# A change to a kernel

A Trainium2 kernel in raw Bass. Each change is traced through the code before it is run; then its result is given, and at the end why.

## The inputs

From the reference program:

~~~python
D_MODEL = 1024
BATCH = 1
SEQ = 512
DEPTH = 1
EPS = 1e-6
HG_HEADS = 8
HG_DK = 128
HG_DV = D_MODEL // HG_HEADS
HG_KW = HG_HEADS * HG_DK
HG_VW = HG_HEADS * HG_DV
HG_CHUNK = 32
CONV_WIDTH = D_MODEL
CONV_K = 31
IN_SIZES = (HG_KW, HG_KW, HG_VW, HG_VW, CONV_WIDTH, CONV_WIDTH, D_MODEL, D_MODEL)
IN_SPLITS = tuple(int(s) for s in np.cumsum(IN_SIZES)[:-1])
N_IN = sum(IN_SIZES)
PEER_HEADS = 8
PEER_NKEYS = 128
PEER_EXPERTS = PEER_NKEYS * PEER_NKEYS
PEER_DQ = 256
PEER_TOPK = 16
PEER_BLOCK = 128
DEPTH_2 = 2
N_MIXERS = 3
HEAD_DIM = 64
BLOCK = 128
D_FF = 4 * D_MODEL
A_HEADS = D_MODEL // HEAD_DIM
A_GROUPS = ((128, 1, 6), (512, 4, 5), (2048, 16, 5))
B_HEADS = D_MODEL // (2 * HEAD_DIM)
C_HEADS = D_MODEL // HEAD_DIM
C_KV_HEADS = 4
C_GROUP = C_HEADS // C_KV_HEADS
GRID_W = 64
ROPE_THETA = 10000.0
AXIS_ROPE_DIM = HEAD_DIM // 2
NUM_BUCKETS = 32
REL_MAX_DISTANCE = 1024
REL_BIAS_HEADS = A_HEADS
_drawn_inputs = setup_inputs
def setup_inputs(seed=0):
    out = dict(first_inputs(seed))
    for name, value in second_inputs(seed + 1).items():
        if name != "x":
            out[name + "_2"] = value
    return out
def setup_inputs(seed=0):
    import zlib
    import numpy as np
    out = dict(_drawn_inputs(seed))
    spreads = {}
    factors = {'ada_b': 2.876,
     'norm1_g': 6.731,
     'hg_norm_g': 8.0,
     'conv_b': 7.927,
     'conv_ln_g': 8.0,
     'conv_ln_b': 8.0,
     'norm2_g': 6.133,
     'norm_mix_g_2': 4.848,
     'norm_final_g_2': 8.237,
     'b_lambda_2': 4.903,
     'b_subln_g_2': 46.441,
     'norm_mlp_g_2': 3.424}
    for name, (base, spread) in spreads.items():
        noise = np.random.default_rng([zlib.crc32(name.encode()), seed]).standard_normal(out[name].shape)
        drawn = base * np.exp(spread * noise) if base else spread * noise
        out[name] = jnp.asarray(drawn.astype(out[name].dtype))
    for name, factor in factors.items():
        out[name] = (out[name] * factor).astype(out[name].dtype)
    return out
~~~

## The kernel

This version passes the check below. Parts that the changes do not touch are left out, as marked.

~~~python
from contextlib import ExitStack, contextmanager
import numpy as np
import concourse.bass as bass
from concourse import mybir
from concourse.alu_op_type import AluOpType as ALU
P = 128
T = 512
D = 1024
KT = D // P
TT = T // P
EPS = 1e-6
HEADS = 8
# ... lines 13 to 25 left out
BANKS = 4
Q_ADA1, Q_HEADS, Q_GATES, Q_WA, Q_WB, Q_WOUT, Q_WQ, Q_PEER = 0, 2, 6, 14, 15, 16, 17, 19
# ... lines 28 to 30 left out
N_SPLIT = 8 * (Q_END - Q_HEADS) - WHOLE
COLS = {}
# ... lines 33 to 39 left out
RS_NORM = (0, 10, 11, 12, 13, 14, 23, 24)
# ... lines 41 to 54 left out
    def done(self, ins):
        self.mark(ins)
        self.wait()
# ... lines 58 to 66 left out
def build(nc, panels, xT, cols, consts, lmask, keysT, oh, rel, blam, outT, gdram, adram, btab, strips_dram):
# ... lines 68 to 71 left out
    v_, s_, g_, t_ = nc.vector, nc.scalar, nc.gpsimd, nc.tensor
    ctx = ExitStack()
    with ctx:
# ... lines 75 to 83 left out
        ps = ctx.enter_context(nc.psum_tensor("ps", [P, 8, 512], F32))
# ... lines 85 to 89 left out
        sq, sq_r = both("sq", [P, KT, T])
# ... lines 91 to 94 left out
        ones = sb("ones", [P, P])
        act_out = sb("act_out", [P, 1, T])
        rbs = sb("rbs", [35, 16])
        ada = sb("ada", [P, 48])
# ... lines 99 to 139 left out
        soff = view(at + 10240, 2, 6, P)
# ... lines 141 to 169 left out
        vtok = view(8192, TT, D)
# ... lines 171 to 173 left out
        qs = sq[:, 3:5, :]
        ks = sq[:, 5:7, :]
# ... lines 176 to 194 left out
        act_step, dve_step, pool_step = sem("act_step"), sem("dve_step"), sem("pool_step")
        setup = sem("setup")
        sq_ready, u_ready = sem("sq_ready"), sem("u_ready")
# ... lines 198 to 200 left out
        tab_done, tab_sb, tab_dram = sem("tab_done"), sem("tab_sb"), sem("tab_dram")
        lb_sem = sem("lb_sem")
        f_ready, lf_ready, b_ready, ek_ready = sem("f_ready"), sem("lf_ready"), sem("b_ready"), sem("ek_ready")
        off_ready, off_done, soff_ready = sem("off_ready"), sem("off_done"), sem("soff_ready")
# ... lines 205 to 209 left out
        m_ready, lnsq_ready, upre = sem("m_ready"), sem("lnsq_ready"), sem("upre")
        shifted = sem("shifted")
# ... lines 212 to 235 left out
        @block.sync
        def _(sp):
            for j in range(RING):
                sp.dma_start(ring[:, j], panels[j]).then_inc(w_slot[j], 16)
            with sp.Fori(0, 8 * Q_END // RING - 1) as i:
                for j in range(RING):
                    sp.wait_ge(gemm_done, i * RING + (j + 1))
                    sp.dma_start(ring[:, j], panels[i * RING + (RING + j)]).then_inc(w_slot[j], 16)
            sp.wait_ge(u_ready, 72)
            sp.dma_start(outT, sq[:]).then_inc(out_done, 16)
            sp.wait_ge(out_done, 16)
        @block.tensor
        def _(pe):
            not_split = [8 * Q_HEADS]
            def start_panel(q8, j, split, unit=8):
                if unit == 4:
                    pe.wait_ge(lo_ready, q8 * 4 + (j + 1 - not_split[0]))
                    pe.wait_ge(bank_free[j], q8 * 1 + 0)
                    return
                if split:
                    pe.wait_ge(lo_ready, q8 * 8 + (j + 1 - not_split[0]))
                else:
                    pe.wait_ge(w_slot[j % RING], q8 * 32 + 16 * (j // RING + 1))
                if not (isinstance(q8, int) and q8 * 2 + j // BANKS == 0):
                    pe.wait_ge(bank_free[j % BANKS], q8 * 2 + j // BANKS)
            def panel(q8, j, x, n=T, unit=8):
                split = isinstance(x, tuple)
                start_panel(q8, j, split, unit)
                out = ps[:, j % BANKS, 0:n]
                for k in range(KT):
                    if split:
                        wh, wl = (w[:, j % RING, k, :] for w in (high_w, ring_r))
                        xh, xl = (part[:, k, :] for part in x)
                        t_.matmul(out, wh, xh, start=(k == 0), stop=False)
                        t_.matmul(out, wh, xl, start=False, stop=False)
                        last = t_.matmul(out, wl, xh, start=False, stop=(k == KT - 1))
                    else:
                        last = t_.matmul(out, ring[:, j % RING, k, :], x[:, k, 0:n], start=(k == 0), stop=(k == KT - 1))
                last.then_inc(gemm_done, 1)
            def panel_tok(q8, j, x):
                start_panel(q8, j, True)
                for tt in range(TT):
                    out = ps[:, j % BANKS, tt * P:(tt + 1) * P]
                    for k in range(KT):
                        wh, wl = (w[:, j % RING, k, :] for w in (high_w, ring_r))
                        xh, xl = (part[:, k, tt * P:(tt + 1) * P] for part in x)
                        t_.matmul(out, xh, wh, start=(k == 0), stop=False)
                        t_.matmul(out, xl, wh, start=False, stop=False)
                        last = t_.matmul(out, xh, wl, start=False, stop=(k == KT - 1))
                last.then_inc(gemm_done, 1)
            def stat(idx, tiles, ready, at):
                if idx:
                    pe.wait_ge(rs_ms, idx)
                for k, tile in enumerate(tiles):
                    pe.wait_ge(ready, at + k + 1)
                    last = t_.matmul(ps[:, 4, :], ones[:], tile, start=(k == 0), stop=(k == len(tiles) - 1))
                last.then_inc(stat_done, 1)
            def norm(r):
                stat(RS_NORM[r], [sq[:, k, :] for k in range(KT)], sq_ready, KT * r)
                pe.wait_ge(u_ready, KT * (r + (2 if r else 1)))
            pe.wait_ge(c_in, 16 * 6)
            for tab in range(2):
                for half in range(2):
# ... lines 299 to 310 stand in the diff
                pe.wait_ge(off_ready, h * 1 + 1)
                t_.matmul(ps[:, 5, 0:P], koff[:, 0, :], qoff[:, 0, :], start=True, stop=True)
                t_.matmul(ps[:, 5, P:2 * P], koff[:, 2, :], qoff[:, 3, :], start=True, stop=True).then_inc(off_done, 1)
                t_.matmul(ps[:, 6, 0:2 * P], koff[:, 3, :], qoff[:, 1:3, :], start=True, stop=True)
                t_.matmul(ps[:, 6, 2 * P:4 * P], koff[:, 1, :], qoff[:, 1:3, :], start=True, stop=True).then_inc(off_done, 1)
            def head_level(h, hh, n):
                bank = 7 if n % 2 == 0 else 5
                if n == 1:
                    pe.wait_ge(soff_ready, h * 2 + 1)
                elif n >= 2:
                    pe.wait_ge(lvl_evac, h * 8 + n)
                if n < 7:
                    pe.wait_ge(x_ready, h * 7 + (n + 1))
                for tt in range(TT):
                    if n < 7:
                        a = b = sq[:, n, tt * P:(tt + 1) * P]
                    else:
                        a, b = kb[:, hh, tt * P:(tt + 1) * P], qb[:, hh, tt * P:(tt + 1) * P]
                    last = t_.matmul(ps[:, bank, tt * P:(tt + 1) * P], a, b, start=True, stop=True)
                last.then_inc(lvl_done, 1)
            PAIRS = {(0, 1): 0, (2, 3): 1, (0, 2): 2, (0, 3): 3, (1, 2): 4, (1, 3): 5}
            def head_pv(h, hh):
                pe.wait_ge(soff_ready, h * 2 + 2)
                pe.wait_ge(lvl_evac, h * 8 + 9)
                for j in range(TT):
                    for i in range(j + 1):
                        S = sd[:, hh, j, :] if i == j else soff[:, hh, PAIRS[i, j], :]
                        last = t_.matmul(ps[:, 6, j * P:(j + 1) * P], vb[:, hh, i, :], S, start=(i == 0), stop=(i == j))
                last.then_inc(v_free, 1)
            def head_stat(h):
                pe.wait_ge(rs_ms, h * 1 + RS_HEAD)
                pe.wait_ge(osq_ready, h * 1 + 1)
                t_.matmul(ps[:, 4, :], ones[:], osq[:], start=True, stop=True).then_inc(stat_done, 1)
            def head_gemm(q8, j0, n):
                if n == 2:
                    panel_tok(q8, j0 + 2, (uT_r, ulo))
                else:
                    panel(q8, j0 + n, (uT_r, ulo))
            def head_step(h, hh, q8n, jn, nxt=True, before=True):
                if nxt:
                    head_gemm(q8n, jn, 0)
                    head_gemm(q8n, jn, 1)
                head_off(h)
                head_level(h, hh, 0)
                if before:
                    head_stat(h - 1 if isinstance(h, int) else h + (-1))
                head_level(h, hh, 1)
                if nxt:
                    head_gemm(q8n, jn, 2)
                for n in (2, 3, 4):
                    head_level(h, hh, n)
                if nxt:
                    head_gemm(q8n, jn, 3)
                for n in (5, 6, 7):
                    head_level(h, hh, n)
                head_pv(h, hh)
            for n in range(4):
                head_gemm(Q_HEADS, 0, n)
            head_step(0, 0, Q_HEADS, 4, before=False)
            with pe.Fori(0, HEADS // 2 - 1) as i:
                head_step(i * 2 + 1, 1, i + (Q_HEADS + 1), 0)
                head_step(i * 2 + 2, 0, i + (Q_HEADS + 1), 4)
            head_step(7, 1, None, None, nxt=False)
            head_stat(7)
            pe.wait_ge(u_ready, 2 * KT)
# ... lines 376 to 382 left out
            for k in range(KT):
                pe.wait_ge(cv_ready, k + 1)
                last = t_.matmul(ps[:, 5, :], ones[:], cv[:, k, :], start=(k == 0), stop=(k == KT - 1))
            last.then_inc(mean_done, 1)
            pe.wait_ge(in_ready, KT)
            for j in range(KT):
                if j == 4:
                    stat(RS_LN, [sq[:, k, :] for k in range(KT)], lnsq_ready, 0)
# ... lines 391 to 397 left out
            norm(1)
# ... lines 399 to 464 left out
            norm(2)
            def attention(s, r, q_qkv, q_wo):
                a = att[s]
                norm(r)
# ... lines 469 to 507 left out
                def bstat(u):
                    pe.wait_ge(rs_ms, u * 1 + RS_B)
                    pe.wait_ge(bsq_ready, u * 1 + 1)
                    t_.matmul(ps[:, 7, :], ones[:], sq[:, 0, :], start=True, stop=True).then_inc(stat_done, 1)
# ... lines 512 to 527 left out
                    values(7, 1, 0, 14, 0)
                    values(7, 1, 1, 15, 1)
                    pe.wait_ge(al_ready, 1)
                    for g in range(3):
                        for qt in range(TT):
                            last = t_.matmul(ps[:, g, qt * P:(qt + 1) * P], wg[:, g, qt:qt + 1].to_broadcast([P, P]), ident,
                                             start=True, stop=True)
                    last.then_inc(alb_done, 1)
                else:
                    logits(0, 0, 0)
                    logits(0, 0, 1)
                    with pe.Fori(0, 3) as i:
                        logits(i * 2 + 1, 1, 0)
                        logits(i * 2 + 1, 1, 1)
                        values(None, 0, 0, i * 2, 0)
                        bstat(i * 2)
                        logits(i * 2 + 2, 0, 0)
                        logits(i * 2 + 2, 0, 1)
                        values(None, 1, 0, i * 2 + 1, 0)
                        bstat(i * 2 + 1)
                    logits(7, 1, 0)
                    logits(7, 1, 1)
                    values(None, 0, 0, 6, 0)
                    bstat(6)
                    values(None, 1, 0, 7, 0)
                    bstat(7)
                pe.wait_ge(a["oT_ready"], 8)
                for j in range(8):
                    panel(q_wo, j, (uT_r, qT_r))
            attention(0, 3, Q_QKV_A, Q_WO_A)
            norm(4)
            hidden(1, Q_MLP_A, 4)
            attention(1, 5, Q_QKV_B, Q_WO_B)
            norm(6)
            hidden(2, Q_MLP_B, 4)
            norm(7)
        LAST = {1: Q_WOUT, 2: Q_PEER + 31, 4: Q_WO_A, 5: Q_MLP_A + 7, 6: Q_WO_B, 7: Q_MLP_B + 7}
        @block.scalar
        def _(act):
            S = Steps(act, act_step)
            for dst, src in ((cc[:], cols), (cst[:], consts), (ohs, oh), (rbs[:], rel), (lm, lmask),
                             (lam, blam)):
                act.dma_start(dst, src).then_inc(c_in, 16)
            act.dma_start(hT[:], xT).then_inc(x_in, 16)
            def taken(q8, j):
                act.wait_ge(gemm_done, q8 * 8 + (j + 1))
            def high(q8, j):
                if isinstance(q8, int) and 8 * q8 + j >= 8 * Q_END:
                    return
                act.wait_ge(w_slot[j % RING], q8 * 32 + 16 * (j // RING + 1))
                s_.activation(high_w[:, j % RING], ring[:, j % RING], ACT.Copy).then_inc(hi_ready, 1)
            def root(idx):
                act.wait_ge(rs_ms, idx + 1)
                s_.activation(sr[:], ms[:], ACT.Sqrt).then_inc(rs_sqrt, 1)
            def norm(r):
                if r:
                    act.wait_ge(stat_done, RS_NORM[r])
                else:
                    act.wait_ge(x_in, 16)
                for k in range(KT):
                    if r == 3:
                        act.wait_ge(u_ready, KT * 3 + k + 1)
                    elif r:
# ... lines 591 to 606 stand in the diff
            s_.activation(lbt[:, 0:16], lbt[:, 0:16], ACT.Exp).then_inc(lb_sem, 1)
# ... lines 608 to 616 stand in the diff
            def head_out(t):
                act.wait_ge(v_free, t * 1 + 3)
                act.wait_ge(og_ready, t * 1 + 2)
                s_.activation(ob[:], ps[:, 6, :], ACT.Copy).then_inc(o_copied, 1)
                act.wait_ge(o_copied, t * 1 + 2)
                s_.activation(osq[:], ob[:], ACT.Square).then_inc(osq_ready, 1)
            def head_root(t):
                act.wait_ge(rs_ms, t * 1 + (RS_HEAD + 1))
                s_.activation(sr[:], ms[:], ACT.Sqrt).then_inc(rs_sqrt, 1)
            def head(h, hh, q8, ahead, before=True):
                j0 = 4 * hh
                taken(q8, j0)
                act.wait_ge(f_ready, h * 1 + 1)
                act.wait_ge(og_ready, h * 1 + 1)
                s_.activation(eb[:], ps[:, 0, :], ACT.Exp, scale=-1.0).then_inc(bank_free[0], 1)
                taken(q8, j0 + 1)
                s_.activation(qb[:, hh, :], ps[:, 1, :], ACT.Copy).then_inc(bank_free[1], 1)
                taken(q8, j0 + 2)
                s_.activation(vb[:, hh], ps[:, 2, :].rearrange("p (a b) -> p a b", a=TT), ACT.Copy).then_inc(bank_free[2], 1)
                taken(q8, j0 + 3)
                s_.activation(gb[:, hh, :], ps[:, 3, :], ACT.Silu).then_inc(bank_free[3], 1)
                if ahead >= 1:
                    for j in (2, 3):
                        high(q8, j0 + 4 + j)
                act.wait_ge(f_ready, h * 1 + 2)
                s_.activation(lf[:], fb[:], ACT.Ln).then_inc(lf_ready, 1)
                act.wait_ge(b_ready, h * 1 + 1)
                s_.activation(eq[:, P:T], bb[:, P:T], ACT.Exp)
                for n in range(3):
                    s_.activation(ek[:, n * P:(n + 1) * P], bb[:, n * P:(n + 1) * P], ACT.Exp, scale=-1.0,
                                  bias=bb[:, n * P + P - 1:n * P + P])
                s_.activation(small[:, 40:42], bb[:, 2 * P - 1:3 * P:P], ACT.Exp).then_inc(ek_ready, 1)
# ... lines 649 to 655 stand in the diff
                if ahead >= 2:
# ... lines 657 to 666 stand in the diff
                head(i * 2 + 2, 0, i + (Q_HEADS + 1), 2)
            head(5, 1, Q_HEADS + 2, 2)
            head(6, 0, Q_HEADS + 3, 1)
            head(7, 1, Q_HEADS + 3, 0)
            head_out(7)
            head_root(7)
            with act.Fori(0, KT) as i:
                q8 = i + Q_GATES
                taken(q8, 0)
                act.wait_ge(bank_free[1], q8 * 2)
                s_.activation(sg[:, 0, :], ps[:, 0, :], ACT.Sigmoid).then_inc(bank_free[0], 1)
                n = 0
                for j in range(2, 8):
                    taken(q8, j)
                    if j in (3, 5):
                        dst = sga if j == 3 else sgb
                        s_.activation(dst[:, bass.ds(i, 1), :], ps[:, j % BANKS, :], ACT.Sigmoid).then_inc(bank_free[j % BANKS], 1)
                    else:
                        s_.activation(ada[:, bass.ds(i * 4 + (16 + n), 1)], ps[:, j % BANKS, 0:1], ACT.Identity,
                                      bias=cc[:, bass.ds(i * 4 + (COLS["ada_b"] + 16 + n), 1)]).then_inc(bank_free[j % BANKS], 1)
                        n += 1
            for j in range(3):
                high(Q_WA, j)
            act.wait_ge(stat_done, RS_LN)
            for k in range(KT):
                act.wait_ge(xc_ready, k + 1)
                s_.activation(sq[:, k, :], cv[:, k, :], ACT.Square).then_inc(lnsq_ready, 1)
                if k in (3, 5, 7):
                    taken(Q_WA, (k - 3) // 2)
                    high(Q_WA, (k - 3) // 2 + 3)
            for j in range(3, 6):
                if j == 4:
                    root(RS_LN)
                taken(Q_WA, j)
                high(Q_WA, j + 3)
            for j in range(6, 8):
                taken(Q_WA, j)
                high(Q_WA, j + 3)
            for k in range(KT):
                act.wait_ge(cvn_ready, k + 1)
                s_.activation(cv[:, k, :], cv[:, k, :], ACT.Silu, bias=col("ln_b", k)).then_inc(cvs_ready, 1)
            for q in (Q_WB, Q_WOUT):
                for j in range(KT):
                    taken(q, j)
                    high(q, j + 3)
            norm(1)
            for j in range(16):
                taken(Q_WQ, j)
                s_.activation(qpeer[:, j, :], ps[:, j % BANKS, :], ACT.Copy).then_inc(bank_free[j % BANKS], 1)
                high(Q_WQ, j + 3)
            act.dma_start(ky, keysT).then_inc(ky_in, 16)
            act.wait_ge(tab_dram, 16)
            act.dma_start(strips_dram, bass.AP(tensor=btab.tensor, offset=P - 1, ap=[[1024, 2 * A_HEADS], [-1, P], [1, STRIP]]))\
               .then_inc(strips_out, 16)
            for hp in range(16):
                act.wait_ge(sc_done, hp + 1)
                s_.activation(qpeer[:, hp, :], ps[:, hp % 4, :], ACT.Copy).then_inc(sc_sb, 1)
            def early(b4, j):
                act.wait_ge(gemm_done, b4 * 4 + (8 * Q_PEER + j + 1))
                act.wait_ge(a_out, b4 * 64 + (16 * j + 16))
                s_.activation(act_out[:, 0, :], ps[:, j, :], ACT.Gelu).then_inc(bank_free[j], 1)
                k = (j + 3) % RING
                act.wait_ge(w_slot[k], b4 * 16 + (16 * (2 * Q_PEER + (j + 3) // RING) + 16))
                s_.activation(high_w[:, k], ring[:, k], ACT.Copy).then_inc(hi_ready, 1)
# ... lines 731 to 733 left out
            with act.Fori(0, TT) as tt:
# ... lines 735 to 744 left out
                for c in range(4):
                    with act.Fori(0, 4) as i:
                        for par in range(2):
                            act.wait_ge(gmm_done, tt * 32 + i * 2 + (8 * c + par + 3))
                            s_.activation(gbuf[:, :, bass.ds(i * 8 + (32 * c + 4 * par), 4)].rearrange("p i t -> p t i"),
                                          ps[:, 6 + par, :].rearrange("p (a b) -> p a b", a=4), ACT.Copy).then_inc(g_evac, 1)
# ... lines 751 to 768 left out
            def up(s, q, g, par, first=False, fetch=True):
# ... lines 770 to 772 left out
                for j in range(8):
# ... lines 774 to 777 left out
                    high(q, j + 3)
            def down(q):
                for j in range(8):
                    taken(q, j)
                    high(q, j + 3)
# ... lines 783 to 793 left out
            def early_down(q, g, par, more=True):
                act.wait_ge(hid_ready[0], g * 8 + 8)
                gates(g + 2, par)
                for j in range(8):
                    fetch(g + (1 + (j + 4) // 8), (j + 4) % 8) if more or j < 4 else None
                    taken(q, j)
                    high(q, j + 3)
# ... lines 801 to 829 left out
            norm(2)
            def attention(s, r, q_qkv):
                a = att[s]
                norm(r)
                def token_major(j):
                    act.wait_ge(vt_done, 8 * s + j + 1)
                    s_.activation(vtok[:, :, j * P:(j + 1) * P], ps[:, 4 + j % 2, :].rearrange("p (a b) -> p a b", a=TT),
                                  ACT.Copy).then_inc(vt_sb, 1)
                for j in range(24):
                    taken(q_qkv, j)
                    if j < 8:
                        ins = s_.activation(qT[:, j, :], ps[:, j % BANKS, :], ACT.Copy, scale=0.125)
                    elif j < 16:
                        ins = s_.activation(kT[:, j - 8, :], ps[:, j % BANKS, :], ACT.Copy)
                    else:
                        if j >= 18:
                            act.wait_ge(vt_done, 8 * s + j - 17)
                        ins = s_.activation(vf[:, j % 2, :], ps[:, j % BANKS, :], ACT.Copy)
                    ins.then_inc(bank_free[j % BANKS], 1)
                    high(q_qkv, j + 3)
# ... lines 850 to 857 left out
                def exps(n, par, hh, more=True):
                    for qt in range(TT):
                        act.wait_ge(a["nm_ready"], n * 8 + (4 * hh + qt + 1))
                        s_.activation(pb[:, par, hh, qt, :], pb[:, par, hh, qt, :], ACT.Exp, bias=nm[:, hh, qt:qt + 1],
# ... lines 862 to 864 left out
                def values(n, par, hh, u):
                    for qt in range(TT):
                        act.wait_ge(a["tr_done"], u * 4 + (qt + 1))
                        s_.activation(pt[:, hh if s == 0 else par, :, qt * P:(qt + 1) * P],
                                      ps[:, 4 + qt % 2, :].rearrange("p (a b) -> p a b", a=TT), ACT.Copy).then_inc(a["pt_ready"], 1)
                    act.wait_ge(a["av_done"], u * 1 + 1)
                    if s == 0:
                        rows = slice(64 * hh, 64 * hh + 64)
                        s_.activation(qT[rows, bass.ds(n, 1), :] if not isinstance(n, int) else qT[rows, n:n + 1, :],
                                      ps[rows, 6 + hh, :], ACT.Copy).then_inc(a["o_ready"], 1)
                    else:
                        s_.activation(sq[:, 1 + par, :], ps[:, 6, :], ACT.Copy).then_inc(a["o_ready"], 1)
                        act.wait_ge(a["o_ready"], u * 1 + 2)
                        act.wait_ge(stat_done, u * 1 + RS_B)
                        s_.activation(sq[:, 0, :], sq[:, 1 + par, :], ACT.Square).then_inc(bsq_ready, 1)
                        act.wait_ge(rs_ms, u * 1 + (RS_B + 1))
                        s_.activation(sr[:], ms[:], ACT.Sqrt).then_inc(rs_sqrt, 1)
                def stage(n, par):
                    sl = slice(n, n + 1) if isinstance(n, int) else bass.ds(n, 1)
                    s_.activation(qs[:, par:par + 1, :], qT[:, sl, :], ACT.Copy).then_inc(a["staged"], 1)
                    s_.activation(ks[:, par:par + 1, :], kT[:, sl, :], ACT.Copy).then_inc(a["staged"], 1)
                    vsl = slice(n * P, n * P + P) if isinstance(n, int) else bass.ds(n * P, P)
                    s_.activation(vs[:, par], vtok[:, :, vsl], ACT.Copy).then_inc(a["staged"], 1)
# ... lines 888 to 894 left out
                if s == 0:
# ... lines 896 to 911 left out
                    exps(7, 1, 1, more=False)
                    values(7, 1, 0, 14)
                    values(7, 1, 1, 15)
                    act.wait_ge(a["lse"], 1)
                    s_.activation(zs[:, 2], zs[:, 1], ACT.Ln).then_inc(a["lse"], 1)
                    act.wait_ge(a["lse"], 3)
                    s_.activation(zs[:, 1], zs[:, 0], ACT.Exp).then_inc(a["lse"], 1)
                    act.wait_ge(alb_done, 1)
                    for g in range(3):
                        s_.activation(alb[:, g, :], ps[:, g, :], ACT.Copy).then_inc(alb_sb, 1)
                else:
                    exps(0, 0, 0)
                    exps(0, 0, 1)
                    with act.Fori(0, 3) as i:
                        exps(i * 2 + 1, 1, 0)
                        exps(i * 2 + 1, 1, 1)
                        values(None, 0, 0, i * 2)
                        stage(i * 2 + 2, 0)
                        exps(i * 2 + 2, 0, 0)
                        exps(i * 2 + 2, 0, 1)
                        values(None, 1, 0, i * 2 + 1)
                        stage(i * 2 + 3, 1)
                    exps(7, 1, 0, more=False)
                    exps(7, 1, 1, more=False)
                    values(None, 0, 0, 6)
                    values(None, 1, 0, 7)
            attention(0, 3, Q_QKV_A)
            for j in range(8):
                taken(Q_WO_A, j)
                high(Q_WO_A, j + 3)
            norm(4)
            hidden(1, Q_MLP_A, 4)
            act.wait_ge(lb_sem, 3)
            s_.activation(lamc[:, 0:2], lamc[:, 0:2], ACT.Exp).then_inc(lb_sem, 1)
            attention(1, 5, Q_QKV_B)
            for j in range(8):
                taken(Q_WO_B, j)
                high(Q_WO_B, j + 3)
            norm(6)
            hidden(2, Q_MLP_B, 4)
            norm(7)
        @block.vector
        def _(ve):
            S = Steps(ve, dve_step)
            def taken(q8, j):
                ve.wait_ge(gemm_done, q8 * 8 + (j + 1))
            def evacuated(q8, j):
                ve.wait_ge(bank_free[j % BANKS], q8 * 2 + (j // BANKS + 1))
            def carry_waits():
                ve.sem_inc(carried, 1)
            def newton(idx):
                ve.wait_ge(rs_sqrt, idx * 1 + 1)
                S.done(v_.reciprocal(rt[:], sr[:]))
                S.done(v_.tensor_tensor(rstd[:], rt[:], rt[:], ALU.mult))
                S.done(v_.tensor_tensor(rstd[:], rstd[:], ms[:], ALU.mult))
                S.done(v_.tensor_scalar(rstd[:], rstd[:], -0.5, 1.5, ALU.mult, ALU.add))
                S.done(v_.tensor_tensor(rstd[:], rstd[:], rt[:], ALU.mult))
            def rsqrt(idx, width, bank=4):
                ve.wait_ge(stat_done, idx * 1 + 1)
                v_.tensor_scalar(ms[:], ps[:, bank, :], 1.0 / width, EPS, ALU.mult, ALU.add).then_inc(rs_ms, 1)
                newton(idx)
            def split_to(high, low, src):
# ... lines 974 to 980 stand in the diff
                    if r < 2:
                        ins.then_inc(upre, 1)
                    elif r in (2, 7):
                        ins.then_inc(u_ready, 1)
                    else:
                        S.done(ins)
                        split_to(uT_r[:, k, :], sq_r[:, k, :], sq[:, k, :]).then_inc(u_ready, 1)
                if r < 2:
                    for k in range(KT):
                        ve.wait_ge(shifted, KT * r + k + 1)
                        split_to(uT_r[:, k, :], (sq_r if r else ulo)[:, k, :], sq[:, k, :]).then_inc(u_ready, 1)
            S.done(v_.memset(ones[:], 1.0))
            S.done(v_.memset(sd[:], 0.0))
            ve.wait_ge(c_in, 16 * 6)
            l0 = cc[:, COLS["lb0"]:COLS["lb0"] + 8]
            l1 = cc[:, COLS["lb1"]:COLS["lb1"] + 8]
            S.done(v_.tensor_tensor(lbt[:, 16:24], l0, l1, ALU.max))
            S.done(v_.tensor_tensor(lbt[:, 0:8], l0, lbt[:, 16:24], ALU.subtract))
            v_.tensor_tensor(lbt[:, 8:16], l1, lbt[:, 16:24], ALU.subtract).then_inc(lb_sem, 1)
            ve.wait_ge(lb_sem, 2)
            S.done(v_.tensor_tensor(lbt[:, 16:24], lbt[:, 0:8], lbt[:, 8:16], ALU.add))
            S.done(v_.reciprocal(lbt[:, 16:24], lbt[:, 16:24]))
            S.done(v_.tensor_tensor(small[:, 8:16], lbt[:, 0:8], lbt[:, 16:24], ALU.mult))
            S.done(v_.tensor_scalar(small[:, 16:24], small[:, 8:16], -1.0, 1.0, ALU.mult, ALU.add))
            for n in range(2):
                S.done(v_.tensor_tensor_reduce(out=lamt[:], in0=lam[:, 2 * n, :], in1=lam[:, 2 * n + 1, :], scale=1.0, scalar=0.0,
                                               op0=ALU.mult, op1=ALU.add, accum_out=lamc[:, n:n + 1]))
            v_.tensor_scalar(subc[:], col("subln"), 1.0 - LAMBDA_INIT, None, ALU.mult).then_inc(lb_sem, 1)
            def gain_of(r):
# ... lines 1010 to 1015 stand in the diff
            ve.wait_ge(tab_dram, 16)
            norm(0, lambda k: small[:, 24 + k:25 + k])
            def seg(x, L):
                y = x.rearrange("p (s w) -> p s w", w=2 * L)
                n = T // (2 * L)
                return y[:, :, 0:L], y[:, :, L:2 * L], y[:, :, L - 1:L].broadcast_to([P, n, L])
            def head_mean(t):
                ve.wait_ge(stat_done, t * 1 + (RS_HEAD + 1))
                v_.tensor_scalar(ms[:], ps[:, 4, :], 1.0 / P, EPS, ALU.mult, ALU.add).then_inc(rs_ms, 1)
            def head_gate(t, hh):
                newton(t + RS_HEAD)
                ve.wait_ge(o_copied, t * 1 + 2)
                S.done(v_.scalar_tensor_tensor(out=osc, in0=ob[:], scalar=cc[:, t + COLS["hgn"]:t + COLS["hgn"] + 1] if isinstance(t, int)
                                               else cc[:, bass.ds(t * 1 + COLS["hgn"], 1)], in1=rstd[:],
                                               op0=ALU.mult, op1=ALU.mult))
                to = og[:, t:t + 1, :] if isinstance(t, int) else og[:, bass.ds(t, 1), :]
                v_.tensor_tensor(to, osc.unsqueeze(1), gb[:, hh, :].unsqueeze(1), ALU.mult).then_inc(og_ready, 1)
            def head(h, hh, q8, before=True):
                j0 = 4 * hh
                evacuated(q8, j0)
                S.done(v_.tensor_scalar(eb[:], eb[:], 1.0, None, ALU.add))
                S.done(v_.reciprocal(fb[:], eb[:]))
                v_.tensor_scalar(fb[:], fb[:], small[:, bass.ds(h * 1 + 16, 1)], small[:, bass.ds(h * 1 + 8, 1)],
                                 ALU.mult, ALU.add).then_inc(f_ready, 1)
                ve.wait_ge(f_ready, h * 1 + 2)
                S.done(v_.tensor_scalar(kb[:, hh, :], fb[:], -1.0, 1.0, ALU.mult, ALU.add))
                ve.wait_ge(lf_ready, h * 1 + 1)
                for n in range(TT):
                    ins = v_.tensor_tensor_scan(out=bb[:, n * P:(n + 1) * P], data0=ones[:], data1=lf[:, n * P:(n + 1) * P],
                                                initial=0.0, op0=ALU.mult, op1=ALU.add)
                ins.then_inc(b_ready, 1)
                ve.wait_ge(b_ready, h * 1 + 1)
                def differences(n):
                    l, r, m = seg(bb, LEVELS[n])
                    dl, dr, _ = seg(db[:, n % 2, :], LEVELS[n])
                    v_.tensor_tensor(dl, m, l, ALU.subtract)
                    v_.tensor_tensor(dr, r, m, ALU.subtract).then_inc(d_ready, 1)
                differences(0)
                ve.wait_ge(ek_ready, h * 1 + 1)
                evacuated(q8, j0 + 1)
                q, k = qb[:, hh, :], kb[:, hh, :]
                S.mark(v_.tensor_tensor(qoff[:, 0:2, :], q[:, P:3 * P].rearrange("p (a b) -> p a b", a=2), eq[:, P:3 * P].rearrange("p (a b) -> p a b", a=2), ALU.mult))
                S.mark(v_.tensor_tensor(qoff[:, 3, :], q[:, 3 * P:], eq[:, 3 * P:], ALU.mult))
                S.done(v_.tensor_tensor(koff[:, 0:3, :], k[:, 0:3 * P].rearrange("p (a b) -> p a b", a=3), ek[:, 0:3 * P].rearrange("p (a b) -> p a b", a=3), ALU.mult))
                v_.tensor_scalar(qoff[:, 2, :], qoff[:, 3, :], small[:, 41:42], None, ALU.mult)
                v_.tensor_scalar(koff[:, 3, :], koff[:, 0, :], small[:, 40:41], None, ALU.mult).then_inc(off_ready, 1)
# ... lines 1062 to 1068 stand in the diff
                            ve.wait_ge(x_ready, h * 7 + n)
                        differences(n + 1)
                    ve.wait_ge(e_ready, h * 7 + (n + 1))
                    dl, dr, _ = seg(db[:, n % 2, :], LEVELS[n])
                    ql, qr, _ = seg(q, LEVELS[n])
                    kl, kr, _ = seg(k, LEVELS[n])
                    xl, xr, _ = seg(sq[:, n, :], LEVELS[n])
                    v_.tensor_tensor(xl, dl, kl, ALU.mult)
                    v_.tensor_tensor(xr, dr, qr, ALU.mult).then_inc(x_ready, 1)
                ve.wait_ge(v_free, h * 1 + 1)
                for n in range(8):
                    ve.wait_ge(lvl_done, h * 8 + (n + 1))
                    if n:
                        ve.wait_ge(lvl_evac, h * 8 + (n + 1))
                    bank = 7 if n % 2 == 0 else 5
                    carry_waits()
                    v_.copy_predicated(sd[:, hh], lm[:, n, :].unsqueeze(1).broadcast_to([P, TT, P]),
                                       ps[:, bank, :].rearrange("p (a b) -> p a b", a=TT)).then_inc(lvl_evac, 1)
            head(0, 0, Q_HEADS, before=False)
            with S.loop(HEADS // 2 - 2, 24) as i:
                head(i * 2 + 1, 1, i + Q_HEADS)
                head(i * 2 + 2, 0, i + (Q_HEADS + 1))
            head(5, 1, Q_HEADS + 2)
            head(6, 0, Q_HEADS + 3)
            taken(Q_HEADS + 3, 7)
            for k in range(KT):
                v_.tensor_tensor(uT[:, k, :], uT_r[:, k, :], ulo[:, k, :], ALU.add).then_inc(u_ready, 1)
            head(7, 1, Q_HEADS + 3)
            head_mean(7)
            head_gate(7, 1)
            PAD = CONV_K - 1
            S.done(v_.memset(glu[:, 0:PAD], 0.0))
            with S.loop(KT, CONV_K - 1) as i:
                q8 = i + Q_GATES
                taken(q8, 1)
                evacuated(q8, 0)
                v_.tensor_tensor(glu[:, PAD:PAD + T], ps[:, 1, :], sg[:, 0, :], ALU.mult).then_inc(bank_free[1], 1)
                ve.wait_ge(bank_free[1], q8 * 2 + 1)
                c = cv[:, bass.ds(i, 1), :]
                def tap(n):
                    return cc[:, bass.ds(i * CONV_K + (COLS["conv_w"] + n), 1)]
                S.done(v_.tensor_scalar(c, glu[:, 0:T].unsqueeze(1), tap(0), cc[:, bass.ds(i * 1 + COLS["conv_b"], 1)], ALU.mult, ALU.add))
                for n in range(1, CONV_K):
                    ins = v_.scalar_tensor_tensor(out=c, in0=glu[:, n:n + T].unsqueeze(1), scalar=tap(n), in1=c, op0=ALU.mult, op1=ALU.add)
                    if n < CONV_K - 1:
                        S.done(ins)
                    else:
                        ins.then_inc(cv_ready, 1)
                        ve.wait_ge(cv_ready, i * 1 + 1)
            taken(Q_GATES + 7, 7)
            for k in range(KT):
                split_to(uT_r[:, k, :], og_r[:, k, :], og[:, k, :]).then_inc(in_ready, 1)
            ve.wait_ge(mean_done, 1)
            S.done(v_.tensor_scalar(mu[:], ps[:, 5, :], 1.0 / D, None, ALU.mult))
            for k in range(KT):
                v_.tensor_tensor(cv[:, k, :], cv[:, k, :], mu[:], ALU.subtract).then_inc(xc_ready, 1)
            for j in range(4):
                taken(Q_WA, j)
                v_.tensor_tensor(sga[:, j, :], sga[:, j, :], ps[:, j % BANKS, :], ALU.mult).then_inc(bank_free[j % BANKS], 1)
            rsqrt(RS_LN, D)
            for k in range(KT):
                v_.scalar_tensor_tensor(out=cv[:, k, :], in0=cv[:, k, :], scalar=col("ln_g", k), in1=rstd[:],
# ... lines 1131 to 1144 left out
            def residual(q8, j, gain=None):
                taken(q8, j)
                if gain is not None:
                    ins = v_.scalar_tensor_tensor(out=hT[:, j, :], in0=ps[:, j % BANKS, :], scalar=ada[:, gain + j:gain + j + 1],
# ... lines 1149 to 1155 left out
            norm(1, lambda k: small[:, 32 + k:33 + k])
# ... lines 1157 to 1255 left out
            norm(2, lambda k: col("final", k))
            def attention(s, r):
                a = att[s]
                norm(r, lambda k: col("mix0" if s == 0 else "mix1", k))
# ... lines 1260 to 1290 left out
                def out_b(u, par):
                    rsqrt(u + RS_B, P, 7)
                    S.done(v_.scalar_tensor_tensor(out=rt[:], in0=sq[:, 1 + par, :], scalar=subc[:, 0:1], in1=rstd[:],
# ... lines 1294 to 1351 left out
            norm(4, lambda k: col("mlp0", k))
# ... lines 1353 to 1359 left out
            norm(6, lambda k: col("mlp1", k))
            hidden(2, Q_MLP_B, 4)
            norm(7, lambda k: col("final2", k))
# ... lines 1363 to 1374 left out
def lay_out(inputs):
    f = {k: np.asarray(v) for k, v in inputs.items()}
    def pan(w):
        K, N = w.shape
        return w.reshape(K // D, KT, P, N // P, P).transpose(0, 3, 2, 1, 4)
# ... lines 1380 to 1387 left out
    ada = pan(f["ada_w"][0])[0]
    z = pan(f["w_in"][0])[0].reshape(8, 8, P, KT, P)
    zq, zf, zi, zg, zca, zcb, zga, zgb = z
    seq = [ada[0:16]]
    seq.append(np.stack([zf, zq, zi, zg], 1).reshape(32, P, KT, P))
    rest = ada[16:48].reshape(8, 4, P, KT, P)
# ... lines 1394 to 1415 left out
    s_, t_ = np.arange(P)[:, None], np.arange(P)[None, :]
# ... lines 1417 to 1438 left out
def kernel(**inputs):
# ... lines 1440 to 1455 left out
    return np.ascontiguousarray(np.asarray(y).transpose(2, 1, 0).reshape(1, T, D))
~~~

## The check

Each version is built for the chip and then run in the instruction-level simulator with its race detector on. The run must end, and the outputs must be finite and agree with the reference within bounds. A version can fail by a data race, a semaphore race, a deadlock, NaN or inf, wrong values, a read of memory that it has not written, or a refusal by the build. The simulator fills memory that was never written with NaN and refuses most reads of bytes that still belong to an earlier tile.

## Change 1, to the kernel above

~~~diff
--- before.py
+++ after.py
@@ -299,12 +299,14 @@
                     last = t_.matmul(ps[0:16, 4 + 2 * tab + half, :], rbs[:], ohs[:, tab, half * 512:half * 512 + 512],
                                      start=True, stop=True)
             last.then_inc(tab_done, 1)
+            pe.wait_ge(tab_sb, 1)
+            stat(0, [sq[:, k, :] for k in range(KT)], sq_ready, 0)
             pe.wait_ge(silu_c, 1)
             cvec = small[:, 0:8].unsqueeze(2)
             for j in range(16):
                 panel(j // 8, j % 8, cvec, 1)
             pe.wait_ge(tab_sb, 4)
-            norm(0)
+            pe.wait_ge(u_ready, KT)
             def head_off(h):
                 pe.wait_ge(lvl_evac, h * 8 + 1)
                 pe.wait_ge(o_copied, h * 1 + 1)
@@ -591,16 +593,19 @@
                         act.wait_ge(bank_free[k % BANKS], 2 * LAST[r] + k // BANKS + 1)
                     s_.activation(sq[:, k, :], hT[:, k, :], ACT.Square).then_inc(sq_ready, 1)
                 root(RS_NORM[r])
-                if r < 2:
-                    for k in range(KT):
-                        act.wait_ge(upre, KT * r + k + 1)
-                        s_.activation(sq[:, k, :], sq[:, k, :], ACT.Identity,
-                                      bias=ada[:, 24 * r + k:24 * r + k + 1]).then_inc(shifted, 1)
+                if r == 1:
+                    shift(r)
+            def shift(r):
+                for k in range(KT):
+                    act.wait_ge(upre, KT * r + k + 1)
+                    s_.activation(sq[:, k, :], sq[:, k, :], ACT.Identity,
+                                  bias=ada[:, 24 * r + k:24 * r + k + 1]).then_inc(shifted, 1)
             act.wait_ge(c_in, 16 * 6)
             s_.activation(small[:, 0:8], cc[:, COLS["c"]:COLS["c"] + 8], ACT.Silu).then_inc(silu_c, 1)
             act.wait_ge(tab_done, 1)
             for n in range(4):
                 s_.activation(gtab[:, n // 2, (n % 2) * 512:(n % 2) * 512 + 512], ps[0:16, 4 + n, :], ACT.Copy).then_inc(tab_sb, 1)
+            norm(0)
             act.wait_ge(tab_sb, 4)
             act.dma_start(btab.rearrange("s h x -> h s x"), gtab).then_inc(tab_dram, 16)
             act.wait_ge(lb_sem, 1)
@@ -608,9 +613,10 @@
             for n in range(16):
                 taken(n // 8, n % 8)
                 s_.activation(ada[:, n:n + 1], ps[:, n % BANKS, 0:1], ACT.Identity, bias=col("ada_b", n)).then_inc(bank_free[n % BANKS], 1)
-            norm(0)
-            for j in range(4):
-                high(Q_HEADS, j)
+                if n >= 13:
+                    high(Q_HEADS, n - 13)
+            shift(0)
+            high(Q_HEADS, 3)
             for j in range(2):
                 taken(Q_HEADS, j)
                 high(Q_HEADS, 4 + j)
@@ -649,7 +655,13 @@
                 for n in range(7):
                     if n == 1 and before:
                         head_out(h + (-1))
-                    if n == 3 and before:
+                    if n == 2:
+                        act.wait_ge(off_done, h * 2 + 1)
+                        s_.activation(soff[:, hh, 0:2, :], ps[:, 5, 0:2 * P].rearrange("p (a b) -> p a b", a=2), ACT.Copy).then_inc(soff_ready, 1)
+                    if n == 3:
+                        act.wait_ge(off_done, h * 2 + 2)
+                        s_.activation(soff[:, hh, 2:6, :], ps[:, 6, :].rearrange("p (a b) -> p a b", a=4), ACT.Copy).then_inc(soff_ready, 1)
+                    if n == 4 and before:
                         head_root(h + (-1))
                     act.wait_ge(d_ready, h * 7 + (n + 1))
                     s_.activation(db[:, n % 2, :], db[:, n % 2, :], ACT.Exp).then_inc(e_ready, 1)
@@ -657,10 +669,6 @@
                     for j in (0, 1):
                         taken(q8, j0 + 4 + j)
                         high(q8, j0 + 8 + j)
-                act.wait_ge(off_done, h * 2 + 1)
-                s_.activation(soff[:, hh, 0:2, :], ps[:, 5, 0:2 * P].rearrange("p (a b) -> p a b", a=2), ACT.Copy).then_inc(soff_ready, 1)
-                act.wait_ge(off_done, h * 2 + 2)
-                s_.activation(soff[:, hh, 2:6, :], ps[:, 6, :].rearrange("p (a b) -> p a b", a=4), ACT.Copy).then_inc(soff_ready, 1)
             head(0, 0, Q_HEADS, 3, before=False)
             with act.Fori(0, HEADS // 2 - 2) as i:
                 head(i * 2 + 1, 1, i + Q_HEADS, 2)
@@ -974,7 +982,8 @@
                 S.done(v_.tensor_scalar(high, src, 1.0, None, ALU.mult))
                 return v_.tensor_tensor(low, src, high, ALU.subtract)
             def norm(r, gain):
-                rsqrt(RS_NORM[r], D)
+                if r:
+                    rsqrt(RS_NORM[r], D)
                 for k in range(KT):
                     ins = v_.scalar_tensor_tensor(out=(hT if r == 2 else sq)[:, k, :], in0=hT[:, k, :], scalar=gain(k),
                                                   in1=rstd[:], op0=ALU.mult, op1=ALU.mult)
@@ -1010,6 +1019,7 @@
                 name = "norm1" if r == 0 else "norm2"
                 S.done(v_.tensor_scalar(small[:, 48:56], ada[:, 24 * r + 8:24 * r + 16], 1.0, None, ALU.add))
                 S.done(v_.tensor_tensor(small[:, 24 + 8 * r:32 + 8 * r], small[:, 48:56], cc[:, COLS[name]:COLS[name] + 8], ALU.mult))
+            rsqrt(0, D)
             for j in range(4):
                 evacuated(1, 4 + j)
             gain_of(0)
@@ -1062,7 +1072,7 @@
                 for n in range(7):
                     if n == 2 and before:
                         head_mean(h + (-1))
-                    if n == 4 and before:
+                    if n == 5 and before:
                         head_gate(h + (-1), 1 - hh)
                     if n < 6:
                         if n:
~~~

### Trace

1. The diff, hunk by hunk.
   - PE setup: `stat(0, ...)` on PSUM bank 4 moves ahead of the 16 ada panels, behind `pe.wait_ge(tab_sb, 1)`. The old `norm(0)` leaves only `pe.wait_ge(u_ready, KT)`.
   - ACT `norm`: the shift loop becomes `shift(r)`, called inside only for `r == 1`.
   - ACT setup: `norm(0)` moves up to directly after the four `gtab` copies, ahead of the btab DMA and the `lb_sem` Exp. `sq`, `sr`, `ms`, `x_in`, `sq_ready`, `rs_ms`, `rs_sqrt`.
   - ACT ada loop: `high(Q_HEADS, n - 13)` at n = 13, 14, 15, then `shift(0)`, then `high(Q_HEADS, 3)`.
   - ACT head: the two `soff` copies (banks 5 and 6, `off_done`, `soff_ready`) move into the level loop at n = 2 and 3; `head_root` goes from n = 3 to 4.
   - DVE `norm`: `rsqrt` only if `r`. DVE setup: `rsqrt(0, D)` goes between the `gain_of` definition and the `evacuated(1, 4 + j)` waits.
   - DVE head: `head_gate` goes from n = 4 to 5.

2. PE, bank 4. Does `stat(0)` overwrite table results that ACT still has to read? The table matmuls write banks 4 to 7 by `ps[0:16, 4 + 2 * tab + half, :]`. ACT's copy n = 0 reads `ps[0:16, 4 + n, :]`, which is bank 4, and increments `tab_sb` to 1 on completion. `pe.wait_ge(tab_sb, 1)` therefore orders the overwrite after that read. ACT's copies of banks 5 to 7 are on other banks. This closes.

3. PE `stat(0)`, semaphores. `if idx:` skips the `rs_ms` wait for index 0. The tiles wait for `sq_ready` 1 to 8, which come from ACT's Square loop. `ones` is written by DVE's memset early in its stream; the table stage has no printed wait on it, but the old first use waited only on `sq_ready` too. Does anything order that memset before the new, earlier matmul? The PE stream reads `ones` after `c_in`, `tab_sb` and `sq_ready`, none of which DVE increments. Formerly the 16 panels ahead of it depended on `silu_c` and `bank_free`, and these are ACT increments; `tab_sb` 4 is ACT as well. So no DVE edge is printed on either path except through `lb_sem`: formerly ACT passed `act.wait_ge(lb_sem, 1)`, which DVE raises after the memset, before its ada copies and Squares. In the new order the Squares precede that wait. Lines 212 to 235 and other left-out lines could hold a setup wait on `ones`, so this stays an open possible race.

4. ACT stream after the move, in program order: `c_in` 96, Silu, `tab_done` 1, four copies, then `norm(0)`. In it: `act.wait_ge(x_in, 16)`, eight Squares raising `sq_ready` to 8, then `root(RS_NORM[0])` with `RS_NORM[0]` = 0. That is `act.wait_ge(rs_ms, idx + 1)`, so `rs_ms >= 1`. Only after it come `act.wait_ge(tab_sb, 4)`, the btab DMA, `act.wait_ge(lb_sem, 1)` and `s_.activation(lbt[:, 0:16], ..., ACT.Exp).then_inc(lb_sem, 1)`. Who raises `rs_ms` for the first time?

5. DVE stream in program order: two memsets, `c_in` 96, the `lbt` max and subtracts, the last with `.then_inc(lb_sem, 1)`, giving `lb_sem` = 1. Next is `ve.wait_ge(lb_sem, 2)`. After it come the add, reciprocal, `small` terms, the two lambda reductions, and `subc` with `.then_inc(lb_sem, 1)`. Then comes the new `rsqrt(0, D)`, whose `v_.tensor_scalar(ms[:], ps[:, bank, :], ...).then_inc(rs_ms, 1)` is the first `rs_ms` increment. The only other printed one is in `head_mean`, later still on the same engine.

6. Could anyone but ACT's Exp bring `lb_sem` from 1 to 2? The printed increments are DVE's subtract (1), ACT's Exp (2), DVE's `subc` (3) and ACT's lambda Exp, which comes after `act.wait_ge(lb_sem, 3)`. The waits for 1, 2 and 3 match that sequence exactly, so the second increment is ACT's Exp on `lbt`.

7. The values then: DVE stands at `lb_sem >= 2` with `lb_sem` = 1. ACT stands at `rs_ms >= 1` with `rs_ms` = 0. PE finishes `stat(0)`, so `stat_done` = 1, but DVE cannot reach the `stat_done` wait in `rsqrt`. ACT's Exp lies behind ACT's own root wait, and DVE's `rsqrt` lies behind DVE's own `lb_sem` wait. Might one queue run past its wait? The Trainium skill's PSUM page calls the ScalarE, VectorE and GpSimdE queues strict FIFO, so neither engine reaches the later instruction. Formerly ACT did the Exp before `norm(0)`, which broke this cycle. The cycle is closed and depends on no timing.

8. PE beside it: after `silu_c` the panels with j = 0 to 3 need no `bank_free`; j = 4 waits for `bank_free[0] >= 1`, an ACT increment in the ada loop behind the same stall. PE stops there too, and SP, waiting on `gemm_done`, stops with it.

9. The rest, briefly. In the heads, the `soff` copy at n = 2 waits for `off_done` 2h + 1. PE's `head_off` needs `o_copied >= h + 1`, which `head_out(h - 1)` gives at n = 1, ahead of the copy on ACT. Level 1 on PE waits for `soff_ready` 2h + 1 before writing bank 5, so the earlier copy only releases it sooner.

10. `head_root` at n = 4 waits for `rs_ms` from `head_mean` at n = 2 on DVE. `head_gate` at n = 5 waits for `rs_sqrt`, raised by ACT ahead of its Exp of level 4, and DVE has waited for that level's `e_ready` by then. No cycle there.

11. `rstd` is kept from `rsqrt(0, D)` to `norm(0, ...)`; `gain_of` writes `small` only, so the value survives. `high(Q_HEADS, 0)` at n = 13 waits for `w_slot[0]` at 80, the reload for panel 16, which SP starts at `gemm_done` 13; `taken` has already seen 14.

12. Weighing: the possible race on `ones` in step 3 depends on unseen lines. The cycle between `act.wait_ge(rs_ms, 1)` and `ve.wait_ge(lb_sem, 2)` is printed in full and occurs on every schedule near the start of the kernel. The expected outcome is a deadlock.

Verdict before the run: it deadlocks (chance of passing: 3 in 100).

### Result

The version failed with a data race.

~~~text
RaceCondition: Single-core race (core 0)
READ(ones) without proper synchronization with prior op WRITE(ones) which is DVE instruction #1, but this READ is only synchronized with DVE instructions through #0.
Prior Instruction I-16051 : DVE Memset out=[dt.float32@ones_set:[[128, 128], [1, 128]]] mode=Const constant=1065353216  update:S[dve_step]++1
Current Instruction I-115 :  PE Matmult wait:S[sq_ready]>=1 out=[dt.float32@ps_set+2048:[[4096, 128], [1, 512]]] in=[dt.float32@sq_set:[[4096, 128], [1, 512]], dt.float32@ones_set:[[128, 128], [1, 128]]] start_tensor_calc=True stop_tensor_calc=False tile_size=(128, 128) tile_position=(0, 0) 
~~~

## Trying a fix

Step 3 found this race: I-115, the first `stat(0)` matmul, waits on `sq_ready` and reads `ones` without the memset I-16051. PE needs a DVE edge; `lb_sem` 1 supplies one. The cycle of steps 4 to 7 also needs Exp before ACT's `norm(0)`.

~~~diff
--- before.py
+++ after.py
@@ -301,4 +301,5 @@
             last.then_inc(tab_done, 1)
             pe.wait_ge(tab_sb, 1)
+            pe.wait_ge(lb_sem, 1)
             stat(0, [sq[:, k, :] for k in range(KT)], sq_ready, 0)
             pe.wait_ge(silu_c, 1)
@@ -606,9 +607,9 @@
             for n in range(4):
                 s_.activation(gtab[:, n // 2, (n % 2) * 512:(n % 2) * 512 + 512], ps[0:16, 4 + n, :], ACT.Copy).then_inc(tab_sb, 1)
-            norm(0)
             act.wait_ge(tab_sb, 4)
             act.dma_start(btab.rearrange("s h x -> h s x"), gtab).then_inc(tab_dram, 16)
             act.wait_ge(lb_sem, 1)
             s_.activation(lbt[:, 0:16], lbt[:, 0:16], ACT.Exp).then_inc(lb_sem, 1)
+            norm(0)
             for n in range(16):
                 taken(n // 8, n % 8)
~~~

DVE raises `lb_sem` to 1 after waiting for the memset, so PE reads `ones` in order; later increments follow that one. Exp raises it to 2 before ACT waits for `rs_ms`, so DVE reaches `rsqrt(0, D)`. The statistic still precedes the ada panels. What remains is a buffer shared through left-out lines that the earlier `high` copies or the later `head_gate` could touch; a pass is likelier than not. Chance of passing: 80 in 100.

The patched version passed the check.

The run confirms that the patch cures the race and that the check meets no deadlock; the patched version was not run on a chip. No run tested a hunk alone. By the code the PE wait is spare order: ACT now passes `act.wait_ge(lb_sem, 1)` before its Squares. Given up is the place of `norm(0)` before the btab DMA and the `lbt` Exp. The forecast's shared buffer was a guess at left-out lines.

## Why change 1 failed

The rule comes from the message: a read must be ordered after another engine's write by semaphores, directly or through a third engine. Before the change ACT passed `act.wait_ge(lb_sem, 1)` ahead of its Squares, so `sq_ready` carried the order from DVE to PE.

The second fault has its own rule: two in-order engines must not each wait for an increment that lies behind the other's wait.

The missing order is real on a chip: the Trainium skill's architecture page calls unsynchronised access by two engines a real hazard. The early memset would likely win the race in time. However, the cycle between `rs_ms` and `lb_sem` would hang the failing version there regardless (not run).

The trace in hindsight. Step 3 found the pair and even the lost `lb_sem` edge, then left it "an open possible race" on the ground that left-out lines could hold a setup wait. Step 12 repeated this and ranked the hang first.

The printed lines were enough. Every PE wait between the table matmuls and `stat` is printed, and so is ACT's path to `sq_ready`. `setup = sem("setup")` has no printed wait on PE.

The ranking also overlooked time. Step 7 itself lets PE finish `stat(0)`, so the unordered matmul executes before the run as a whole comes to rest. A checker that judges by synchronisation objects at that first matmul, however long before it the memset ran.

The cycle of steps 4 to 7 agrees with the printed code, but no run showed it. The patched version does not have it, because `norm(0)` now follows the `lbt` Exp.

To carry over. When a block is moved ahead of a wait, list every buffer that the consumers of its increments read, constants such as `ones` included, and find the semaphore path to each writer. A race at an instruction that still executes is reported before a later hang.
